# A change to a kernel

A Trainium2 kernel in raw Bass. Each change is traced through the code before it is run; then its result is given, and at the end why.

## The inputs

From the reference program:

~~~python
D_MODEL = 1024
BATCH = 1
SEQ = 256
DEPTH = 2
GRID_W = 64
CTX_LEN = 256
EPS = 1e-6
N_MOD = 9
DN_HEADS = 4
DN_HEAD_DIM = 128
DN_WIDTH = DN_HEADS * DN_HEAD_DIM
CONV_WIDTH = 3
DN_CHUNK = 64
DIFF_HEADS = 4
DIFF_QK_DIM = 64
DIFF_V_DIM = 2 * DIFF_QK_DIM
DIFF_WIDTH = DIFF_HEADS * DIFF_V_DIM
Q_BLOCK = 128
ROPE_BASE = 10000.0
RET_HEADS = 8
RET_KEY_DIM = D_MODEL // RET_HEADS
RET_VALUE_DIM = 2 * RET_KEY_DIM
RET_V_WIDTH = RET_HEADS * RET_VALUE_DIM
RET_CHUNK = 64
D_FF = 2816
N_AB_LAYERS = (DEPTH + 1) // 2
N_RET_LAYERS = DEPTH // 2
AB_SIZES = [DN_WIDTH] * 4 + [2 * DN_HEADS] * 2 + [DIFF_WIDTH] * 3
AB_IN = sum(AB_SIZES)
RET_SIZES = [RET_HEADS * RET_KEY_DIM] * 2 + [RET_V_WIDTH] * 2
RET_IN = sum(RET_SIZES)
kernel_name = "hybrid_deltanet_diffattn_retention_macaron_dit"
F32 = jnp.float32
~~~

The reference program's inputs, by name, type and shape:

~~~text
x: float32 [1, 256, 1024]
c: float32 [1, 1024]
ctx: float32 [1, 256, 1024]
c_ctx: float32 [1024]
ada_w: float32 [2, 1024, 9216]
ada_b: float32 [2, 9216]
norm_w: float32 [2, 3, 1024]
final_norm_w: float32 [1024]
ffn_w_in: float32 [2, 2, 1024, 5632]
ffn_w_out: float32 [2, 2, 2816, 1024]
ab_w_in: float32 [1, 1024, 3600]
ab_conv_w: float32 [1, 3, 1536]
dn_A_log: float32 [1, 2, 4]
dn_dt_bias: float32 [1, 2, 4]
dn_norm_w: float32 [1, 128]
diff_lambda: float32 [1, 4, 64]
diff_subln_w: float32 [1, 128]
ab_w_out: float32 [1, 1024, 1024]
ret_w_in: float32 [1, 1024, 6144]
ret_decay_logit: float32 [1, 2, 8]
ret_w_out: float32 [1, 2048, 1024]
~~~

## The kernel

This version passes the check below. Parts that the changes do not touch are left out, as marked.

~~~python
import math
import numpy as np
import concourse.bass as bass
from concourse import mybir
F32 = mybir.dt.float32
F32R = mybir.dt.float32r
BF16 = mybir.dt.bfloat16
ALU = mybir.AluOpType
ACT = mybir.ActivationFunctionType
AX = mybir.AxisListType
P = 128
D = 1024
KD = D // P
SEQ = 256
T = 2 * SEQ
NT = T // P
FF = 2816
NF = FF // P
FA, FB = 12, 10
DNH, DFH, RH = 4, 4, 8
EPS = 1e-6
LAMBDA_INIT = 0.8 - 0.6 * math.exp(0.0)
NADA = 2 * 9 * KD
CTX, LAT = slice(0, SEQ), slice(SEQ, T)
NEG = -1.0e30
LEVELS = 7
C_ID, C_ONE, C_TRIF, C_TRIB, C_CUTF, C_CUTB, C_ROTD, C_ROTR = range(8)
C_COSD, C_SIND = 8 * P, 8 * P + SEQ
NCONST = 8 * P + 2 * SEQ
# ... lines 30 to 34 left out
    def rotation(size):
        r = np.zeros((P, P))
        h = size // 2
        for o in range(P):
            if o % size < h:
                r[o + h, o] = -1.0
            else:
                r[o - h, o] = 1.0
        return r
    blocks += [rotation(32), rotation(P)]
    f32 = np.float32
    axis = 32
# ... lines 47 to 53 left out
    const = np.concatenate([np.asarray(b, f32) for b in blocks] + [np.cos(ang), np.sin(ang)], axis=1)
# ... lines 55 to 69 left out
    def __init__(self, sem):
        self.sem, self.n, self.i, self.k = sem, 0, 0, 0
    def inc(self, instruction, by=1):
        instruction.then_inc(self.sem, by)
        self.n += by
    def now(self):
        return self.n + self.i * self.k
    def enter(self, i, k):
        self.i, self.k, self.at = i, k, self.n
    def wait_by(self, eng):
        eng.wait_ge(self.sem, self.now())
    def leave(self, rounds):
        assert self.n - self.at == self.k, (self.n, self.at, self.k)
        self.n = self.at + rounds * self.k
        self.i = self.k = 0
def stages(names):
    return {name: n + 1 for n, name in enumerate(names)}
def build(nc, a):
    sems = {}
    def sem(name):
        if name not in sems:
            sems[name] = nc.alloc_semaphore(name)
        return sems[name]
# ... lines 93 to 95 left out
    def put(name, shape, dt=F32, at=None):
        size = int(np.prod(shape[1:])) * (2 if dt == BF16 else 4)
        if at is None:
            at = cursor[0]
            cursor[0] += (size + 31) // 32 * 32
            assert cursor[0] <= end, (name, cursor[0], end)
        return nc.alloc_sbuf_tensor_at(name, shape, dt, offset=at), at
    x, _ = put("x", [P, KD, T])
    h_hi, at_h = put("h_hi", [P, KD, T], F32R)
    h_lo, _ = put("h_lo", [P, KD, T], F32R)
# ... lines 106 to 110 left out
    w_lo[1], _ = put("w_lo1", [P, 2048], F32R)
    ada_w, at_ada = put("ada_w", [P, 2, D])
    silu_c, _ = put("silu_c", [P, 2, D])
    ada_product, _ = put("ada_product", [P, D], BF16)
    at_r = cursor[0]
    cursor[0] += 72 * 1024
    sil, at_sil = put("sil", [P, 2, T])
    prod, at_prod = put("prod", [P, 2, T])
    const, _ = put("const", [P, NCONST])
    mcol, _ = put("mcol", [P, 2, NADA])
    mbias, _ = put("mbias", [P, NADA])
    norm_g, _ = put("norm_g", [P, 7, KD])
    mod, _ = put("mod", [P, 6, 3, 2, KD])
    mod_tmp, _ = put("mod_tmp", [P, 2, KD])
    conv_w, _ = put("conv_w", [P, 12, 3])
    vecs, _ = put("vecs", [P, 8])
    gate_in, _ = put("gate_in", [P, 2, 32])
    small, _ = put("small", [P, 512])
    hid_hi, _ = put("hid_hi", [P, FA, T], F32R, at=at_r)
    hid_lo, _ = put("hid_lo", [P, FA, T], F32R, at=at_r + FA * T * 4)
    KB = 1024
    dn, _ = put("dn", [P, 4, DNH, T], at=at_r)
    df, _ = put("df", [P, 3 * DFH, T], at=at_r + 32 * KB)
    df_v, _ = put("df_v", [P, NT, DFH, P], at=at_r + 56 * KB)
    df_o, _ = put("df_o", [P, NT, DFH, P], at=at_r + 64 * KB)
    k_tok, _ = put("k_tok", [P, NT, DNH, P], at=at_h)
    v_tok, _ = put("v_tok", [P, NT, DNH, P], at=at_h + 8 * KB)
    dn_sq, _ = put("dn_sq", [P, 2, DNH, T], at=at_h + 16 * KB)
    gram_t, delta_t, sys_t, cut_t, inv_n, inv_t, xbuf, v_new, state, k_stage = ([None, None] for _ in range(10))
    spots = [at_r + 32 * KB + 2 * KB * i for i in range(12)] + [at_h + 16 * KB + 2 * KB * i for i in range(8)]
    for d in range(2):
        for buf, name in ((delta_t, "decay_t"), (gram_t, "qk_t"), (sys_t, "sys_t"), (cut_t, "cut_t"),
                          (inv_n, "inv"), (inv_t, "inv_t"), (xbuf, "xbuf"), (v_new, "v_new"),
                          (state, "state"), (k_stage, "k_stage")):
            buf[d], _ = put(f"{name}{d}", [P, DNH, P], at=spots.pop(0))
    levels, _ = put("levels", [P, 2 * LEVELS * P], at=at_ring)
    dn_o, _ = put("dn_o", [P, NT, DNH, P], at=at_ring + 8 * KB)
    y_f, _ = put("y_f", [P, 8, T], at=at_r)
    merge_sq, _ = put("merge_sq", [P, 8, P], at=at_ring + 16 * KB)
    merge_o, _ = put("merge_o", [P, 8, P], at=at_ring + 20 * KB)
    rq, _ = put("rq", [P, RH, SEQ], at=at_r)
    rk, _ = put("rk", [P, RH, T], at=at_r + 8 * KB)
    rv, _ = put("rv", [P, NT, 2 * D], at=at_r + 24 * KB)
    rg, _ = put("rg", [P, 16, SEQ], at=at_r + 56 * KB)
    ry_hi, _ = put("ry_hi", [P, 16, SEQ], F32R, at=at_r + 56 * KB)
    ry_lo, _ = put("ry_lo", [P, 16, SEQ], F32R, at=at_r + 8 * KB)
    rc, _ = put("rc", [P, 12 * SEQ], at=at_ada)
    r_decay = [put(f"r_decay{i}", [P, 4 * SEQ], at=at_h + 4 * KB * i)[0] for i in range(2)]
# ... lines 159 to 161 left out
    r_square, _ = put("r_square", [P, 2 * SEQ], at=at_h + 28 * KB)
    ps = nc.alloc_psum_tensor("ps", [P, 8, 512], F32)
    NRM = 4
    def c_(i):
        return const[:, i * P:(i + 1) * P]
    ident, ones = c_(C_ID), c_(C_ONE)
    def over(ap, n):
        return ap.unsqueeze(1).to_broadcast([P, n, ap.shape[1]])
    def spread(ap, n):
        return ap.unsqueeze(2).to_broadcast([P, ap.shape[1], n])
    runs = []
    def run(name, n, elems, source):
        s0 = sum(r[2] for r in runs)
        runs.append((name, s0, n, elems, source))
    def ffn_runs(j):
        def up(f0):
            return lambda r: a["w_up"][j, bass.ds(f0 + r, 1)].rearrange("a p n -> (a p) n")
        def down(f0, nf):
            return lambda r: a["w_down"][j, bass.ds(r, 1), :, f0 * P:(f0 + nf) * P].rearrange("a p n -> (a p) n")
        run(f"up{j}a", FA, 2048, up(0))
        run(f"down{j}a", KD, FA * P, down(0, FA))
        run(f"up{j}b", FB, 2048, up(FA))
        run(f"down{j}b", KD, FB * P, down(FA, FB))
    def tiles(key, t0):
        return lambda r: a[key][bass.ds(t0 + r, 1)].rearrange("a p n -> (a p) n")
    ffn_runs(0)
# ... lines 188 to 191 left out
    run("about", KD, D, tiles("w_ab_out", 0))
# ... lines 193 to 200 left out
    R = {r[0]: r for r in runs}
    STEPS = sum(r[2] for r in runs)
    ELEMS = [r[3] for r in runs for _ in range(r[2])]
    def walk(eng, name, body, tallies=(), skip=0):
        _, s0, n, _, _ = R[name]
# ... lines 206 to 240 left out
    h_lo_done = sem("h_lo_done")
    ada_ready = [sem(f"ada_ready{i}") for i in range(2)]
    ada_dot = sem("ada_dot")
    loaded = sem("loaded")
    c_silu = sem("c_silu")
    norms = ["n00", "n01", "n02", "n10", "n11", "n12", "fin"]
    chunks_before = {n: KD * i for i, n in enumerate(norms)}
    ups_before = {}
    count = 0
    for j in range(4):
        for part, nf in (("a", FA), ("b", FB)):
            ups_before[f"up{j}{part}"] = count
            count += nf
    RESIDENT = 13
    def sp_program(sp):
        for dst, key in ((x[:], "xT"),):
            sp.dma_start(dst, a[key]).then_inc(loaded, 16)
        sp.dma_start(silu_c[:, 0, :], a["c_ctx"].partition_broadcast(P)).then_inc(loaded, 16)
        sp.dma_start(silu_c[:, 1, :], a["c"][0, :].partition_broadcast(P)).then_inc(loaded, 16)
        for dst, key in ((const[:], "const"), (mbias[:], "mbias"), (norm_g[:], "norm_g"), (conv_w[:], "conv_w"),
                         (vecs[:, 0:1], "dn_norm"), (vecs[:, 1:2], "subln")):
            sp.dma_start(dst, a[key]).then_inc(loaded, 16)
        sp.dma_start(gate_in[:, 0, :], a["a_log"][0, :].partition_broadcast(P)).then_inc(loaded, 16)
        sp.dma_start(gate_in[:, 1, :], a["dt_bias"][0, :].partition_broadcast(P)).then_inc(loaded, 16)
        sp.dma_start(small[:, 0:16], a["ret_decay"][0, :].partition_broadcast(P)).then_inc(loaded, 16)
        sp.dma_start(small[:, 64:320], a["lam"][0, :].partition_broadcast(P)).then_inc(loaded, 16)
        for name, s0, n, elems, source in runs:
            def load(s, slot, r, wait=True):
                if wait:
                    sp.wait_ge(lo_ready, s - 1)
                src = source(r)
                sp.dma_start(w_raw[slot][:, 0:elems], src).then_inc(raw_ready[slot], 16)
            first = 0
            if s0 == 0:
                load(0, 0, 0, wait=False)
                load(1, 1, 1, wait=False)
                first = 2
            m = (n - first) // 2
            if m >= 2:
                with sp.Fori(0, m) as i:
                    for b in range(2):
                        load(s0 + first + 2 * i + b, (s0 + first + b) % 2, first + 2 * i + b)
                first += 2 * m
            for r in range(first, n):
                load(s0 + r, (s0 + r) % 2, r)
        sp.wait_ge(sem("out_ready"), 1)
        sp.dma_start(a["out"], x[:, :, LAT]).then_inc(sem("out_stored"), 16)
        sp.wait_ge(sem("out_stored"), 16)
    ADA = {"start": 16, "f0": 60, "about": 8, "f1": 60}
    ADA_BEFORE_DN = ADA["start"] + ADA["f0"] + 2
    def pool_program(pool):
        def tile(t, slot, wait=True):
            if wait:
                pool.wait_ge(ada_dot, 2 * t - 2)
            pool.dma_start(ada_w[:, slot, :], a["ada"][bass.ds(t, 1)].rearrange("a p n -> (a p) n")) \
                .then_inc(ada_ready[slot], 16)
        tile(0, 0, wait=False)
        tile(1, 1, wait=False)
        with pool.Fori(0, (ADA_BEFORE_DN - 2) // 2) as i:
            for b in range(2):
                tile(2 + 2 * i + b, b)
        pool_deltanet(pool)
        with pool.Fori(0, (NADA - ADA_BEFORE_DN) // 2) as i:
            for b in range(2):
                tile(ADA_BEFORE_DN + 2 * i + b, b)
        pool_retention(pool)
    order_a = Tally(sem("scalar_order"))
    def split_hi(act, s, slot, elems, deferred=False):
        act.wait_ge(raw_ready[slot], 8 * (s - slot) + 16)
        if not (isinstance(s, int) and s < 2):
            act.wait_ge(step_done, s - 1)
        act.activation(w_hi[slot][:, 0:elems], w_raw[slot][:, 0:elems], ACT.Copy).then_inc(hi_ready, 1)
    def act_up(act, name, cols):
        u0 = ups_before[name]
        n = cols.stop - cols.start
        def body(s, slot, r, ahead):
            act.wait_ge(step_done, s + 1)
            act.activation(sil[:, slot, 0:n], ps[:, 2 * slot, cols], ACT.Silu).then_inc(silu_done, 1)
            if ahead:
                split_hi(act, s + 2, slot, ahead)
            act.wait_ge(acc_free, s + 3)
            act.activation(hid_hi[:, bass.ds(r, 1), cols].rearrange("p a n -> p (a n)"), prod[:, slot, 0:n],
                           ACT.Copy).then_inc(hidden_hi, 1)
        walk(act, name, body)
    def act_plain(act, name):
        def body(s, slot, r, ahead):
            if ahead:
                split_hi(act, s + 2, slot, ahead)
        walk(act, name, body)
    def act_square(act, norm, r, slot, cols):
        n = cols.stop - cols.start
        if not (isinstance(r, int) and chunks_before[norm] + r < 2):
            act.wait_ge(ssq_done, chunks_before[norm] + r - 1)
        act.activation(prod[:, slot, 0:n], x[:, bass.ds(r, 1), cols].rearrange("p a n -> p (a n)"),
                       ACT.Square).then_inc(sq_ready, 1)
    warm_root, _ = put("warm_root", [P, 1])
    warmed = sem("warmed")
    def act_down_norm(act, name, norm, cols):
        s0 = R[name][1]
        def body(s, slot, r, ahead):
            if ahead:
                split_hi(act, s + 2, slot, ahead)
            if isinstance(r, int) and r == KD - 1:
                act.activation(warm_root[:], vecs[:, 2:3], ACT.Sqrt).then_inc(warmed, 1)
            act.wait_ge(acc_free, s + 3)
            act_square(act, norm, r, slot, cols)
        walk(act, name, body)
    def act_root(act, norm, t0, scale):
        k = norms.index(norm)
        act.wait_ge(ssq_done, chunks_before[norm] + KD)
        act.activation(small[:, 320 + 16 * k + t0:320 + 16 * k + NT], ps[:, NRM, t0:NT], ACT.Sqrt, bias=vecs[:, 2:3],
                       scale=scale).then_inc(root_done, 1)
    def act_modulate(act, norm):
        k, base_c = norms.index(norm), chunks_before[norm]
        def one(c, b):
            act.wait_ge(normed, base_c + c + 1)
            if not (isinstance(c, int) and base_c + c < 2):
                act.wait_ge(h_lo_done, base_c + c - 1)
            for st, cols in live(norm):
                last = act.activation(sil[:, b, cols], prod[:, b, cols], ACT.Identity,
                                      bias=mod[:, k, 1, st, bass.ds(c, 1)], scale=mod[:, k, 0, st, bass.ds(c, 1)])
            last.then_inc(shifted, 1)
            act.wait_ge(shifted, base_c + c + 1)
            cols = streams_of(norm)
            act.activation(h_hi[:, bass.ds(c, 1), cols].rearrange("p a n -> p (a n)"), sil[:, b, cols],
                           ACT.Copy).then_inc(h_hi_done, 1)
        one(0, 0)
        one(1, 1)
        with act.Fori(0, (KD - 2) // 2) as i:
            for b in range(2):
                one(2 * i + 2 + b, b)
    def streams_of(norm):
        return slice(live(norm)[0][1].start, T)
    def live(norm):
        return ((1, LAT),) if norm in ("n12", "fin") else ((0, CTX), (1, LAT))
    ALL = slice(0, T)
    def scalar_program(act):
        act.wait_ge(loaded, 16 * RESIDENT)
        act.wait_ge(sem("eps_set"), 1)
        split_hi(act, 0, 0, ELEMS[0])
        split_hi(act, 1, 1, ELEMS[1])
        act.activation(silu_c[:], silu_c[:], ACT.Silu).then_inc(c_silu, 1)
        for r in range(KD):
            act_square(act, "n00", r, r % 2, ALL)
        act_root(act, "n00", 0, 1.0 / D)
        act_modulate(act, "n00")
        act_up(act, "up0a", ALL)
        act_plain(act, "down0a")
        act_up(act, "up0b", ALL)
        act_down_norm(act, "down0b", "n01", ALL)
        act_root(act, "n01", 0, 1.0 / D)
        act_modulate(act, "n01")
        act_ab(act)
        act_down_norm(act, "about", "n02", ALL)
        act_root(act, "n02", 0, 1.0 / D)
        act_modulate(act, "n02")
        act_up(act, "up1a", ALL)
        act_plain(act, "down1a")
        act_up(act, "up1b", ALL)
        act_down_norm(act, "down1b", "n10", ALL)
        act_root(act, "n10", 0, 1.0 / D)
        act_modulate(act, "n10")
        act_up(act, "up2a", ALL)
        act_plain(act, "down2a")
        act_up(act, "up2b", ALL)
        act_down_norm(act, "down2b", "n11", ALL)
        act_root(act, "n11", 0, 1.0 / D)
        act_modulate(act, "n11")
        act_ret(act)
        act_down_norm(act, "retout", "n12", LAT)
        act_root(act, "n12", 2, 1.0 / D)
        act_modulate(act, "n12")
        act_up(act, "up3a", LAT)
        act_plain(act, "down3a")
        act_up(act, "up3b", LAT)
        act_down_norm(act, "down3b", "fin", LAT)
        act_root(act, "fin", 2, 1.0 / D)
    order_v = Tally(sem("vector_order"))
    def split_lo(dve, s, slot, elems):
        dve.wait_ge(hi_ready, s + 1)
        dve.tensor_tensor(w_lo[slot][:, 0:elems], w_raw[slot][:, 0:elems], w_hi[slot][:, 0:elems].bitcast(F32),
                          ALU.subtract).then_inc(lo_ready, 1)
    def ada_tile(dve, t, slot):
        dve.wait_ge(ada_ready[slot], 8 * (t - slot) + 16)
        for st in range(2):
            if not (isinstance(t, int) and t == 0 and st == 0):
                dve.wait_ge(ada_dot, 2 * t + st)
            dve.scalar_tensor_tensor(out=ada_product[:], in0=ada_w[:, slot, :], scalar=1.0, in1=silu_c[:, st, :],
                                     op0=ALU.mult, op1=ALU.mult, accum_out=mcol[:, st, bass.ds(t, 1)]) \
               .then_inc(ada_dot, 1)
    ada_next = [0]
    def dve_up(dve, name, cols, ada):
        u0, t0 = ups_before[name], ada_next[0]
        n = cols.stop - cols.start
        def body(s, slot, r, ahead):
            dve.wait_ge(silu_done, u0 + r + 1)
            if not (isinstance(r, int) and u0 + r < 2):
                dve.wait_ge(hidden_lo, u0 + r - 1)
            dve.tensor_tensor(prod[:, slot, 0:n], sil[:, slot, 0:n], ps[:, 2 * slot + 1, cols], ALU.mult) \
               .then_inc(acc_free, 1)
            if ahead:
                split_lo(dve, s + 2, slot, ahead)
            dve.wait_ge(hidden_hi, u0 + r + 1)
            dve.tensor_tensor(hid_lo[:, bass.ds(r, 1), cols].rearrange("p a n -> p (a n)"), prod[:, slot, 0:n],
                              hid_hi[:, bass.ds(r, 1), cols].rearrange("p a n -> p (a n)").bitcast(F32),
                              ALU.subtract).then_inc(hidden_lo, 1)
            for q in range(ada):
                ada_tile(dve, t0 + ada * r + q, (t0 + q) % 2)
        walk(dve, name, body, skip=2)
        ada_next[0] += ada * R[name][2]
    def dve_down(dve, name, norm_gate, streams, ada):
        k, t0 = norms.index(norm_gate), ada_next[0]
        def body(s, slot, r, ahead):
            dve.wait_ge(step_done, s + 1)
            for st, cols in streams:
                xc = x[:, bass.ds(r, 1), cols].rearrange("p a n -> p (a n)")
                last = dve.scalar_tensor_tensor(out=xc, in0=ps[:, 2 * slot, cols],
                                                scalar=mod[:, k, 2, st, bass.ds(r, 1)], in1=xc,
                                                op0=ALU.mult, op1=ALU.add)
            last.then_inc(acc_free, 1)
            if ahead:
                split_lo(dve, s + 2, slot, ahead)
            if ada:
                ada_tile(dve, t0 + r, (t0 + slot + R[name][1]) % 2)
        walk(dve, name, body)
        ada_next[0] += R[name][2] if ada else 0
    def dve_mod(dve, norm):
        k = norms.index(norm)
        t = 3 * KD * k
        def bias(m):
            return over(mbias[:, t + m * KD:t + (m + 1) * KD], 2)
        dve.wait_ge(ada_dot, 2 * (t + 3 * KD)) if norm != "n00" else None
        order_v.inc(dve.tensor_tensor(mod_tmp[:], mcol[:, :, t + KD:t + 2 * KD], bias(1), ALU.add))
        order_v.wait_by(dve)
        order_v.inc(dve.scalar_tensor_tensor(out=mod[:, k, 0], in0=mod_tmp[:], scalar=1.0,
                                             in1=over(norm_g[:, k, :], 2), op0=ALU.add, op1=ALU.mult))
        dve.tensor_tensor(mod[:, k, 1], mcol[:, :, t:t + KD], bias(0), ALU.add).then_inc(mod_ready, 1)
        order_v.wait_by(dve)
    def dve_gate(dve, norm):
        k = norms.index(norm)
        t = 3 * KD * k + 2 * KD
        dve.wait_ge(ada_dot, 2 * (t + KD))
        order_v.inc(dve.tensor_tensor(mod_tmp[:], mcol[:, :, t:t + KD], over(mbias[:, t:t + KD], 2), ALU.add))
        order_v.wait_by(dve)
        order_v.inc(dve.tensor_scalar(mod[:, k, 2], mod_tmp[:], 1.0 if k % 3 == 1 else 0.5, None, ALU.mult))
        order_v.wait_by(dve)
    def dve_rstd(dve, norm, t0):
        k = norms.index(norm)
        root = small[:, 320 + 16 * k:320 + 16 * k + NT]
        inv = small[:, 328 + 16 * k:328 + 16 * k + NT]
        dve.wait_ge(root_done, k + 1)
        dve.wait_ge(acc_free, 2)
        order_v.inc(dve.reciprocal(inv[:, t0:NT], root[:, t0:NT]))
        order_v.wait_by(dve)
        for t in range(t0, NT):
            last = dve.tensor_scalar(sil[:, 0, t * P:(t + 1) * P], ident, inv[:, t:t + 1], None, ALU.mult)
        last.then_inc(diag_done, 1)
    def dve_modulate(dve, norm):
        base_c, cols = chunks_before[norm], streams_of(norm)
        dve.wait_ge(rstd_done, norms.index(norm) + 1)
        dve.wait_ge(mod_ready, norms.index(norm) + 1)
        def flat(ap, c):
            return ap[:, bass.ds(c, 1), cols].rearrange("p a n -> p (a n)")
        def normalise(c, b):
            if not (isinstance(c, int) and base_c + c < 2):
                dve.wait_ge(shifted, base_c + c - 1)
            dve.tensor_tensor(prod[:, b, cols], flat(x, c), ps[:, NRM, cols], ALU.mult).then_inc(normed, 1)
        def lo_part(c, b):
            dve.wait_ge(h_hi_done, base_c + c + 1)
            dve.tensor_tensor(flat(h_lo, c), sil[:, b, cols], flat(h_hi, c).bitcast(F32), ALU.subtract) \
               .then_inc(h_lo_done, 1)
        normalise(0, 0)
        normalise(1, 1)
        with dve.Fori(0, (KD - 2) // 2) as i:
            for b in range(2):
                lo_part(2 * i + b, b)
                normalise(2 * i + 2 + b, b)
        lo_part(KD - 2, 0)
        lo_part(KD - 1, 1)
        dve.wait_ge(h_lo_done, base_c + KD)
    BOTH = ((0, CTX), (1, LAT))
    ONLY = ((1, LAT),)
    def vector_program(dve):
        dve.memset(vecs[:, 2:3], EPS).then_inc(sem("eps_set"), 1)
        for slot in range(2):
            dve.memset(sil[:, slot], 0.0).then_inc(acc_free, 1)
        split_lo(dve, 0, 0, ELEMS[0])
        split_lo(dve, 1, 1, ELEMS[1])
        dve.wait_ge(loaded, 16 * RESIDENT)
        order_v.inc(dve.tensor_scalar(vecs[:, 1:2], vecs[:, 1:2], 1.0 - LAMBDA_INIT, None, ALU.mult))
        dve.wait_ge(c_silu, 1)
        with dve.Fori(0, ADA["start"] // 2) as i:
            for b in range(2):
                dve.wait_ge(ada_ready[b], 16 * (i + 1))
                for st in range(2):
                    dve.scalar_tensor_tensor(out=ada_product[:], in0=ada_w[:, b, :], scalar=1.0,
                                             in1=silu_c[:, st, :], op0=ALU.mult, op1=ALU.mult,
                                             accum_out=mcol[:, st, bass.ds(2 * i + b, 1)]).then_inc(ada_dot, 1)
                    dve.wait_ge(ada_dot, 4 * i + 2 * b + st + 1)
        ada_next[0] = ADA["start"]
        dve.wait_ge(ada_dot, 2 * ADA["start"])
        dve_mod(dve, "n00")
        dve_rstd(dve, "n00", 0)
        dve_modulate(dve, "n00")
        dve_up(dve, "up0a", ALL, 2)
        dve_gate(dve, "n00")
        dve_down(dve, "down0a", "n00", BOTH, 1)
        dve_up(dve, "up0b", ALL, 2)
        dve_down(dve, "down0b", "n00", BOTH, 1)
        dve_mod(dve, "n01")
        dve_rstd(dve, "n01", 0)
        dve_modulate(dve, "n01")
        dve_ab(dve)
        dve_gate(dve, "n01")
        dve_down(dve, "about", "n01", BOTH, 1)
        dve_mod(dve, "n02")
        dve_rstd(dve, "n02", 0)
        dve_modulate(dve, "n02")
        dve_gate(dve, "n02")
# ... lines 560 to 563 left out
        dve_mod(dve, "n10")
        dve_rstd(dve, "n10", 0)
        dve_modulate(dve, "n10")
        dve_gate(dve, "n10")
# ... lines 568 to 571 left out
        dve_mod(dve, "n11")
        dve_rstd(dve, "n11", 0)
        dve_modulate(dve, "n11")
        dve_ret(dve)
# ... lines 576 to 590 left out
        last.then_inc(sem("out_ready"), 1)
    def products(pe, out, slot, off, nk, rhs_hi, rhs_lo, first=True, last=True):
        for k in range(nk):
            hi = w_hi[slot][:, off + k * P:off + (k + 1) * P]
            lo = w_lo[slot][:, off + k * P:off + (k + 1) * P]
            pe.matmul(out, lo, rhs_hi(k), start=first and k == 0, stop=False)
            pe.matmul(out, hi, rhs_lo(k), start=False, stop=False)
            mm = pe.matmul(out, hi, rhs_hi(k), start=False, stop=last and k == nk - 1)
        return mm
    def pe_ready(pe, s):
        pe.wait_ge(lo_ready, s + 1)
        pe.wait_ge(acc_free, s + 1)
    def pair_products(pe, s, slot, cols, norm=None):
        pe_ready(pe, s)
        for k in range(KD if norm else 0):
            pe.wait_ge(h_lo_done, chunks_before[norm] + k + 1)
            for u in range(2):
                mm = products(pe, ps[:, 2 * slot + u, cols], slot, u * D + k * P, 1, lambda _: h_hi[:, k, cols],
                              lambda _: h_lo[:, k, cols], k == 0, k == KD - 1)
        for u in range(0 if norm else 2):
            mm = products(pe, ps[:, 2 * slot + u, cols], slot, u * D, KD,
                          lambda k: h_hi[:, k, cols], lambda k: h_lo[:, k, cols])
        mm.then_inc(step_done, 1)
    def pe_pairs(pe, name, cols, norm=None):
        def body(s, slot, r, ahead):
            pair_products(pe, s, slot, cols, norm if isinstance(r, int) and r == 0 else None)
        walk(pe, name, body, skip=2)
    def pe_ssq(pe, norm, r, slot, t0):
        pe.wait_ge(sq_ready, chunks_before[norm] + r + 1)
        off = t0 * P
        for t in range(t0, NT):
            mm = pe.matmul(ps[:, NRM, t:t + 1], prod[:, slot, t * P - off:(t + 1) * P - off], ones[:, 0:1],
                           start=isinstance(r, int) and r == 0 and t == t0,
                           stop=isinstance(r, int) and r == KD - 1, skip_group_check=True)
        mm.then_inc(ssq_done, 1)
    def pe_down(pe, name, nk, hi, lo, cols, norm=None, up=None, t0=0, ready=None):
        s0 = R[name][1]
        def body(s, slot, r, ahead):
            pe_ready(pe, s)
            if up and isinstance(r, int) and r == 0:
                pe.wait_ge(hidden_lo, up - 1)
            off = s
            for k in range(nk):
                if up and isinstance(r, int) and r == 0 and k == nk - 1:
                    pe.wait_ge(hidden_lo, up)
                if ready and isinstance(r, int) and r == 0:
                    ready(k)
                whi = w_hi[slot][:, k * P:(k + 1) * P]
                wlo = w_lo[slot][:, k * P:(k + 1) * P]
                pe.matmul(ps[:, 2 * slot, cols], wlo, hi(k), start=k == 0, stop=False)
                pe.matmul(ps[:, 2 * slot, cols], whi, lo(k), start=False, stop=False)
                mm = pe.matmul(ps[:, 2 * slot, cols], whi, hi(k), start=False, stop=k == nk - 1)
            mm.then_inc(step_done, 1)
            if norm and not (isinstance(r, int) and r == 0):
                pe_ssq(pe, norm, r - 1, 1 - slot, t0)
        walk(pe, name, body, skip=2)
        if norm:
            pe_ssq(pe, norm, KD - 1, (s0 + KD - 1) % 2, t0)
    def pe_rstd(pe, norm, t0):
        pe.wait_ge(diag_done, norms.index(norm) + 1)
        pe.matmul(ps[:, NRM, t0 * P:T], ones, sil[:, 0, t0 * P:T], start=True, stop=True).then_inc(rstd_done, 1)
    def pe_ffn(pe, j, cols, of, norm, t0):
        for part, nf in (("a", FA), ("b", FB)):
            name = f"up{j}{part}"
            pe_pairs(pe, name, cols, norm=of if part == "a" else None)
            pe_down(pe, f"down{j}{part}", nf, lambda k: hid_hi[:, k, cols], lambda k: hid_lo[:, k, cols], cols,
                    norm=norm if part == "b" else None, up=ups_before[name] + nf, t0=t0)
    def tensor_program(pe):
        pe.wait_ge(loaded, 16 * RESIDENT)
        for r in range(KD):
            pe_ssq(pe, "n00", r, r % 2, 0)
        pe_rstd(pe, "n00", 0)
        pe_ffn(pe, 0, ALL, "n00", "n01", 0)
        pe_rstd(pe, "n01", 0)
        pe_ab(pe)
        pe_down(pe, "about", KD, lambda k: h_hi[:, k, :], lambda k: h_lo[:, k, :], ALL, norm="n02")
        pe_rstd(pe, "n02", 0)
        pe_ffn(pe, 1, ALL, "n02", "n10", 0)
        pe_rstd(pe, "n10", 0)
        pe_ffn(pe, 2, ALL, "n10", "n11", 0)
        pe_rstd(pe, "n11", 0)
        pe_ret(pe)
        pe_down(pe, "retout", 16, lambda k: ry_hi[:, k, :], lambda k: ry_lo[:, k, :], LAT, norm="n12", t0=2,
                ready=lambda k: pe.wait_ge(r_lo, k // 2 + 1))
        pe_rstd(pe, "n12", 2)
        pe_ffn(pe, 3, LAT, "n12", "fin", 2)
        pe_rstd(pe, "fin", 2)
    dnf = dn[:].rearrange("p a h t -> p (a h) t")
    S_AB = R["ab"][1]
    gates, _ = put("gates", [P, 12, 32])
    ab_tok, G_Y, G_ABS, G_EXP, G_S, G_S2, G_POLY, G_OUT = (gates[:, n, :] for n in range(8))
    log_decay, beta, g_tmp = gates[:, 8, :], gates[:, 9, :], gates[:, 10, :]
    ab_raw, _ = put("ab_raw", [P, NT, 16])
    qk_inv, _ = put("qk_inv", [P, 2, NT, 4], at=at_ring + 26 * KB)
    qk_root, _ = put("qk_root", [P, 2, NT, 4], at=at_ring + 27 * KB)
    dsm, _ = put("dsm", [P, 2, 6, 4])
    la_stage, _ = put("la_stage", [P, 2, 4])
    attn_s, _ = put("attn_s", [P, 16])
    merge_s, _ = put("merge_s", [P, NT, 24], at=at_ring + 24 * KB)
# ... lines 690 to 715 left out
    def act_softplus(act, n, use):
        act.wait_ge(abs_ready, use)
        act.activation(G_EXP[:, 0:n], G_ABS[:, 0:n], ACT.Exp, scale=-1.0).then_inc(exp_ready, 1)
# ... lines 719 to 724 left out
    ATTN = [(h, qt, SEQ if qt < 2 else T) for h in range(DFH) for qt in range(NT)]
    S_DIFF_END = R["conv"][1]
# ... lines 727 to 846 left out
    def act_conv(act):
        def body(s, slot, r, ahead):
            act.wait_ge(step_done, s + 1)
            if not (isinstance(r, int) and r == 0):
                act.wait_ge(conv_out, r)
            for u in range(2):
                act.activation(prod[:, u, :], ps[:, 2 * slot + u, :], ACT.Copy,
                               scale=conv_w[:, bass.ds(2 * r + u, 1), 1:2].rearrange("p a b -> p (a b)")) \
                   .then_inc(conv_center, 1)
            if ahead:
                split_hi(act, s + 2, slot, ahead)
            act.wait_ge(acc_free, s + 3)
            act.activation(dnf[:, bass.ds(2 * r, 2), :], prod[:], ACT.Silu).then_inc(conv_out, 1)
        walk(act, "conv", body, skip=2)
        def z_body(s, slot, r, ahead):
            if r == 0:
                split_hi(act, s + 2, slot, ahead)
            act.wait_ge(acc_free, s + 3)
            act.activation(dnf[:, 12 + 2 * r:14 + 2 * r, :], prod[:], ACT.Silu).then_inc(conv_out, 1)
        walk(act, "z", z_body)
    def dve_conv(dve):
# ... lines 868 to 883 left out
        def z_body(s, slot, r, ahead):
            dve.wait_ge(step_done, s + 1)
            dve.wait_ge(conv_out, 6 + r)
            dve.tensor_copy(prod[:], ps[:, 2 * slot:2 * slot + 2, :]).then_inc(acc_free, 1)
            if r == 0:
                split_lo(dve, s + 2, slot, ahead)
        walk(dve, "z", z_body)
    def pe_ab16(pe):
        s, slot = S_AB, S_AB % 2
# ... lines 893 to 975 left out
    PE_ST = stages(["G", "KK", "QK", "X0"] + inverse + ["W", "V", "O", "S"])
    ACT_ST = stages(["GC", "EG", "EL", "EC", "DEC", "DC"] + [f"X{l}" for l in range(1, LEVELS)] + ["WN"])
    DVE_ST = stages(["CUT", "DSUB", "SYS", "QKM", "M0", "T0", "U0", "M1"]
# ... lines 979 to 984 left out
    CUTS, TRIS = (C_CUTF, C_CUTB), (C_TRIF, C_TRIB)
    LAST = (P - 1, 0)
    def need(eng, which, table, d, it, stage):
        eng.wait_ge(which[d], it * len(table) + table[stage])
    def chunk(d, stream, b):
        return 2 * stream + (b if d == 0 else 1 - b)
    def heads(buf):
        return buf[:].rearrange("p h d -> p (h d)")
    def joined(ap, l, side):
        return ap.rearrange("p (n s b) -> p n s b", s=2, b=1 << l)[:, :, side, :]
    def bank(n, d):
        return ps[:, 2 * n + d, :]
    def bank4(n, d):
        return bank(n, d).rearrange("p (h d) -> p h d", h=4)
    def pool_deltanet(pool):
        pool.wait_ge(k_feat_done, NT)
        pool.wait_ge(gates_ready, 1)
        for stream in range(2):
            for b in range(2):
                it = 2 * stream + b
                for d in range(2):
                    tt = chunk(d, stream, b)
                    if it:
                        pool.wait_ge(dn_dve[d], it * len(DVE_ST))
                    pool.tensor_copy(k_stage[d][:], dn[:, 1, :, bass.ds(tt * P, P)]).then_inc(staged[d], 1)
                    pool.tensor_copy(la_stage[:, d, :], log_decay[:, bass.ds(tt * 8 + 4 * d, 4)]).then_inc(staged[d], 1)
    def pe_deltanet(pe):
        pe.wait_ge(qk_inverse, 1)
# ... lines 1013 to 1107 left out
                def beta_of(d, h):
                    return beta[:, bass.ds(chunk(d, stream, b) * 8 + 4 * d + h, 1)]
# ... lines 1110 to 1176 left out
    def dve_mask(dve, d, l):
        m = levels[:, (d * LEVELS + l) * P:(d * LEVELS + l + 1) * P]
        dve.tensor_tensor(cut_t[d][:], sys_t[d][:], over(m, 4), ALU.mult).then_inc(dn_dve[d], 1)
# ... lines 1180 to 1224 left out
    def pe_merge(pe):
        for t in range(NT):
            pe.wait_ge(merge_scaled, t + 1)
            if t >= 2:
                pe.wait_ge(merge_dn, t - 1)
                pe.wait_ge(merge_df, t - 1)
            for h in range(8):
                mm = pe.transpose(ps[:, 2 * (t % 2) + h // 4, (h % 4) * P:(h % 4 + 1) * P], merge_o[:, h, :], ident)
            mm.then_inc(merge_turned, 1)
        pe.wait_ge(y_lo_done, KD)
        pe.wait_ge(merge_df, NT)
    def pe_ab(pe):
        pe_pairs(pe, "diff", ALL, norm="n01")
        pe_diff(pe)
        pe_pairs(pe, "conv", ALL)
        pe_pairs(pe, "z", ALL)
        pe_ab16(pe)
        pe_gates(pe)
        pe_deltanet(pe)
        pe_merge(pe)
    def act_ab(act):
        act_plain(act, "diff")
        act_diff(act)
        act_conv(act)
        act_gates(act)
        act_deltanet(act)
        act_merge(act)
        act.wait_ge(merge_dn, NT)
        for s in (S_AB + 1, S_AB + 2):
            split_hi(act, s, s % 2, ELEMS[s])
    def dve_ab(dve):
        def body(s, slot, r, ahead):
            dve.wait_ge(step_done, s + 1)
            dve.tensor_copy(df[:, bass.ds(2 * r, 2), :], ps[:, 2 * slot:2 * slot + 2, :]).then_inc(acc_free, 1)
            if ahead:
                split_lo(dve, s + 2, slot, ahead)
# ... lines 1261 to 1272 left out
    lg, _ = put("lg", [P, 32])
    rs, _ = put("rs", [P, 2, 6])
# ... lines 1275 to 1279 left out
    LEAD, LAG = 1, 2
    def head_slots(eng, body):
        def straight(h):
            body(h, h % 2, lambda g: 0 <= h + g < RH)
        for h in range(-LEAD, LAG):
            straight(h)
        with eng.Fori(0, (RH - LEAD - LAG) // 2) as i:
            for b in range(2):
                body(2 * i + LAG + b, b, lambda g: True)
        for h in range(LAG + (RH - LEAD - LAG) // 2 * 2, RH + LAG):
            straight(h)
    sil2 = [sil[:, i, :].rearrange("p (a t) -> p a t", a=2) for i in range(2)]
    prod2 = [prod[:, i, :].rearrange("p (a t) -> p a t", a=2) for i in range(2)]
    S_RQ, S_RV, S_RG = R["retq"][1], R["retv"][1], R["retg"][1]
    COS_R, SIN_R = rc[:, 10 * SEQ:11 * SEQ], rc[:, 11 * SEQ:12 * SEQ]
    def pool_retention(pool):
        pool.wait_ge(ada_dot, 2 * NADA)
        pool.dma_start(rc[:], a["ret_tables"]).then_inc(tables_ready, 16)
        pool.wait_ge(rroped, 8)
        pool.wait_ge(step_done, S_RG + 8)
        with pool.Fori(0, RH // 2) as i:
            for b in range(2):
                pool.tensor_copy(r_kst[b][:], rk[:, bass.ds(2 * i + b, 1), :].rearrange("p a t -> p (a t)")) \
                    .then_inc(r_staged, 1)
            pool.wait_ge(r_scores, 2 * i + 2)
    def pe_rotate(pe, s, slot, r):
        pe.wait_ge(acc_free, s + 3)
        pe.matmul(ps[:, 5 + slot, :], c_(C_ROTR), sil[:, slot, :], start=True, stop=True).then_inc(rrot, 1)
    def pe_ret(pe):
        def lagged(name, cols, follow):
            s0, n = R[name][1], R[name][2]
            def body(s, slot, r, ahead):
                pair_products(pe, s, slot, cols, "n11" if name == "retq" and isinstance(r, int) and r == 0 else None)
                if not (isinstance(r, int) and r == 0):
                    follow(s - 1, 1 - slot, r - 1)
            walk(pe, name, body, skip=2)
            follow(s0 + n - 1, (s0 + n - 1) % 2, n - 1)
        lagged("retq", LAT, lambda s, slot, r: pe_rotate(pe, s, slot, r))
        lagged("retk", ALL, lambda s, slot, r: pe_rotate(pe, s, slot, r))
        def turn_v(s, slot, r):
            pe.wait_ge(acc_free, s + 3)
            if not (isinstance(r, int) and r == 0):
                pe.wait_ge(v_placed, r)
            else:
                pe.wait_ge(rroped, 8)
            for u in range(2):
                for t in range(NT):
                    mm = pe.transpose(ps[:, 5 + t // 2, (t % 2) * 256 + u * P:(t % 2) * 256 + (u + 1) * P],
                                      sil[:, u, t * P:(t + 1) * P], ident)
            mm.then_inc(v_turned, 1)
# ... lines 1330 to 1363 left out
        def v_body(s, slot, r, ahead):
            if ahead:
                split_hi(act, s + 2, slot, ahead)
            if not (isinstance(r, int) and r == 0):
                place_v(r - 1)
        def place_v(r):
            act.wait_ge(v_turned, r + 1)
            act.activation(rv[:, :, bass.ds(r * 256, 256)],
                           ps[:, 5:7, :].rearrange("p b (t n) -> p (b t) n", t=2), ACT.Copy).then_inc(v_placed, 1)
        walk(act, "retv", v_body, skip=2)
        place_v(7)
        def g_body(s, slot, r, ahead):
            if ahead:
                split_hi(act, s + 2, slot, ahead)
            act.wait_ge(acc_free, s + 3)
            act.activation(rg[:, bass.ds(2 * r, 2), :], sil2[0 if slot == S_RG % 2 else 1], ACT.Silu) \
               .then_inc(g_placed, 1)
# ... lines 1381 to 1412 left out
        def rope(r, slot, out, total):
            dve.wait_ge(rrot, total + r + 1)
            dve.tensor_tensor(prod2[slot], ps[:, 5 + slot, :].rearrange("p (a t) -> p a t", a=2), over(SIN_R, 2), ALU.mult)
            order_v.inc(dve.tensor_tensor(out, sil2[slot], over(COS_R, 2), ALU.mult))
            order_v.wait_by(dve)
            dve.tensor_tensor(out, out, prod2[slot], ALU.add).then_inc(rroped, 1)
        def q_out(r):
            return rq[:, bass.ds(2 * r, 2), :]
        def k_out(r):
            return rk[:, bass.ds(2 * r, 2), LAT]
# ... lines 1423 to 1425 left out
            def body(s, slot, r, ahead):
                dve.wait_ge(step_done, s + 1)
                if name == "retk":
                    dve.tensor_copy(rk[:, bass.ds(2 * r, 2), CTX], ps[:, 2 * slot:2 * slot + 2, CTX])
                dve.tensor_copy(sil2[slot], ps[:, 2 * slot:2 * slot + 2, LAT]).then_inc(acc_free, 1)
                if ahead:
                    split_lo(dve, s + 2, slot, ahead)
                if r >= 1:
                    rope(r - 1, 1 - slot, out(r - 1), total)
# ... lines 1435 to 1438 left out
        def v_body(s, slot, r, ahead):
            dve.wait_ge(step_done, s + 1)
            if not (isinstance(r, int) and r == 0):
                dve.wait_ge(v_turned, r)
            else:
                dve.wait_ge(rroped, 8)
            dve.tensor_copy(sil[:], ps[:, 2 * slot:2 * slot + 2, :]).then_inc(acc_free, 1)
            if ahead:
                split_lo(dve, s + 2, slot, ahead)
        walk(dve, "retv", v_body, skip=2)
        def g_body(s, slot, r, ahead):
            dve.wait_ge(step_done, s + 1)
            if isinstance(r, int) and r == 0:
                dve.wait_ge(v_turned, 8)
            if not (isinstance(r, int) and r < 2):
                dve.wait_ge(g_placed, r - 1)
            dve.tensor_copy(sil2[0 if slot == S_RG % 2 else 1], ps[:, 2 * slot:2 * slot + 2, LAT]).then_inc(acc_free, 1)
            if ahead:
                split_lo(dve, s + 2, slot, ahead)
# ... lines 1458 to 1498 left out
    with nc.Block() as block:
        @block.sync
        def _(sp):
            sp_program(sp)
        @block.gpsimd
        def _(pool):
            pool_program(pool)
        @block.scalar
        def _(act):
            scalar_program(act)
        @block.vector
        def _(dve):
            vector_program(dve)
        @block.tensor
        def _(pe):
            tensor_program(pe)
def lay_out(x, c, ctx, c_ctx, ada_w, ada_b, norm_w, final_norm_w, ffn_w_in, ffn_w_out, ab_w_in, ab_conv_w,
            dn_A_log, dn_dt_bias, dn_norm_w, diff_lambda, diff_subln_w, ab_w_out, ret_w_in, ret_decay_logit,
            ret_w_out):
    def columns(w, n):
        k = w.shape[0] // P
        return w.reshape(k, P, n, P).transpose(2, 1, 0, 3).reshape(n, P, k * P)
    def pairs(w, n):
        return columns(w, n).reshape(n // 2, 2, P, -1).transpose(0, 2, 1, 3).reshape(n // 2, P, -1)
    const, levels, ret = constants()
    tokens = np.concatenate([ctx[0], x[0]], axis=0)
    w = ab_w_in[0]
    return {
        "xT": tokens.T.reshape(KD, P, T).transpose(1, 0, 2),
        "c": c, "c_ctx": c_ctx,
        "ada": ada_w.transpose(0, 2, 1).reshape(NADA, P, D),
        "mbias": ada_b.reshape(NADA, P).T,
        "norm_g": np.concatenate([norm_w.reshape(6, D), final_norm_w[None]]).reshape(7, KD, P).transpose(2, 0, 1),
        "w_up": ffn_w_in.reshape(4, KD, P, 2, NF, P).transpose(0, 4, 2, 3, 1, 5).reshape(4, NF, P, 2 * D),
        "w_down": ffn_w_out.reshape(4, NF, P, KD, P).transpose(0, 3, 2, 1, 4).reshape(4, KD, P, FF),
        "w_ab": np.concatenate([pairs(w[:, 2064:3600], 12), pairs(w[:, 0:2048], 16)]),
        "w_ab16": w[:, 2048:2064].reshape(KD, P, 16).transpose(1, 0, 2).reshape(P, KD * 16),
        "w_ab_out": columns(ab_w_out[0], KD),
        "w_ret": pairs(ret_w_in[0], 48),
        "w_ret_out": columns(ret_w_out[0], KD),
        "conv_w": ab_conv_w[0].reshape(3, 12, P).transpose(2, 1, 0),
        "dn_norm": dn_norm_w.reshape(P, 1), "subln": diff_subln_w.reshape(P, 1),
        "a_log": np.tile(dn_A_log.reshape(1, 8), (1, NT)), "dt_bias": np.tile(dn_dt_bias.reshape(1, 8), (1, NT)),
        "ret_decay": ret_decay_logit.reshape(1, 16), "lam": diff_lambda.reshape(1, 256),
        "const": const, "levels": levels, "ret_tables": ret,
    }
def kernel(**inputs):
    from concourse import bacc
    from concourse.bass_utils import run_bass_kernel_spmd
    arrays = {k: np.ascontiguousarray(v) for k, v in lay_out(**{k: np.asarray(v) for k, v in inputs.items()}).items()}
    nc = bacc.Bacc("TRN2", target_bir_lowering=False, num_devices=1)
    aps = {}
    for name, v in arrays.items():
        aps[name] = nc.dram_tensor(f"in_{name}", v.shape, mybir.dt.from_np(v.dtype), kind="ExternalInput").ap()
    aps["out"] = nc.dram_tensor("out_y", (P, KD, SEQ), F32, kind="ExternalOutput").ap()
# ... lines 1554 to 1558 left out
~~~

## The check

Each version is built for the chip and then run in the instruction-level simulator with its race detector on. The run must end, and the outputs must be finite and agree with the reference within bounds. A version can fail by a data race, a semaphore race, a deadlock, NaN or inf, wrong values, a read of memory that it has not written, or a refusal by the build. The simulator fills memory that was never written with NaN and refuses most reads of bytes that still belong to an earlier tile.

## Change 1, to the kernel above

~~~diff
--- before.py
+++ after.py
@@ -128,6 +128,8 @@
     small, _ = put("small", [P, 512])
     hid_hi, _ = put("hid_hi", [P, FA, T], F32R, at=at_r)
     hid_lo, _ = put("hid_lo", [P, FA, T], F32R, at=at_r + FA * T * 4)
+    ada0, _ = put("ada0", [P, KD, 2 * D], at=at_r)
+    c_cols = small[:, 440:440 + 2 * KD]
     KB = 1024
     dn, _ = put("dn", [P, 4, DNH, T], at=at_r)
     df, _ = put("df", [P, 3 * DFH, T], at=at_r + 32 * KB)
@@ -251,13 +253,17 @@
         for part, nf in (("a", FA), ("b", FB)):
             ups_before[f"up{j}{part}"] = count
             count += nf
-    RESIDENT = 13
+    RESIDENT = 11
+    ADA_START = 2 * KD
+    c_loaded, x_loaded = sem("c_loaded"), sem("x_loaded")
+    ada0_ready, ada0_done = [sem(f"ada0_ready{k}") for k in range(KD)], sem("ada0_done")
     def sp_program(sp):
-        for dst, key in ((x[:], "xT"),):
-            sp.dma_start(dst, a[key]).then_inc(loaded, 16)
+        sp.dma_start(c_cols, a["c_cols"]).then_inc(c_loaded, 16)
+        sp.dma_start(x[:], a["xT"]).then_inc(x_loaded, 16)
+        sp.dma_start(const[:], a["const"]).then_inc(x_loaded, 16)
         sp.dma_start(silu_c[:, 0, :], a["c_ctx"].partition_broadcast(P)).then_inc(loaded, 16)
         sp.dma_start(silu_c[:, 1, :], a["c"][0, :].partition_broadcast(P)).then_inc(loaded, 16)
-        for dst, key in ((const[:], "const"), (mbias[:], "mbias"), (norm_g[:], "norm_g"), (conv_w[:], "conv_w"),
+        for dst, key in ((mbias[:], "mbias"), (norm_g[:], "norm_g"), (conv_w[:], "conv_w"),
                          (vecs[:, 0:1], "dn_norm"), (vecs[:, 1:2], "subln")):
             sp.dma_start(dst, a[key]).then_inc(loaded, 16)
         sp.dma_start(gate_in[:, 0, :], a["a_log"][0, :].partition_broadcast(P)).then_inc(loaded, 16)
@@ -286,19 +292,20 @@
         sp.wait_ge(sem("out_ready"), 1)
         sp.dma_start(a["out"], x[:, :, LAT]).then_inc(sem("out_stored"), 16)
         sp.wait_ge(sem("out_stored"), 16)
-    ADA = {"start": 16, "f0": 60, "about": 8, "f1": 60}
-    ADA_BEFORE_DN = ADA["start"] + ADA["f0"] + 2
+    ADA_BEFORE_DN = ADA_START + 60 + 2
     def pool_program(pool):
         def tile(t, slot, wait=True):
             if wait:
                 pool.wait_ge(ada_dot, 2 * t - 2)
-            pool.dma_start(ada_w[:, slot, :], a["ada"][bass.ds(t, 1)].rearrange("a p n -> (a p) n")) \
+            pool.dma_start(ada_w[:, slot, :], a["ada"][bass.ds(t - ADA_START, 1)].rearrange("a p n -> (a p) n")) \
                 .then_inc(ada_ready[slot], 16)
-        tile(0, 0, wait=False)
-        tile(1, 1, wait=False)
-        with pool.Fori(0, (ADA_BEFORE_DN - 2) // 2) as i:
+        for k in range(KD):
+            pool.dma_start(ada0[:, k, :], a["ada0"][k]).then_inc(ada0_ready[k], 16)
+        tile(ADA_START, 0, wait=False)
+        tile(ADA_START + 1, 1, wait=False)
+        with pool.Fori(0, (ADA_BEFORE_DN - ADA_START - 2) // 2) as i:
             for b in range(2):
-                tile(2 + 2 * i + b, b)
+                tile(ADA_START + 2 + 2 * i + b, b)
         pool_deltanet(pool)
         with pool.Fori(0, (NADA - ADA_BEFORE_DN) // 2) as i:
             for b in range(2):
@@ -375,14 +382,17 @@
         return ((1, LAT),) if norm in ("n12", "fin") else ((0, CTX), (1, LAT))
     ALL = slice(0, T)
     def scalar_program(act):
-        act.wait_ge(loaded, 16 * RESIDENT)
+        act.wait_ge(c_loaded, 16)
+        act.activation(c_cols, c_cols, ACT.Silu).then_inc(c_silu, 1)
         act.wait_ge(sem("eps_set"), 1)
-        split_hi(act, 0, 0, ELEMS[0])
-        split_hi(act, 1, 1, ELEMS[1])
-        act.activation(silu_c[:], silu_c[:], ACT.Silu).then_inc(c_silu, 1)
+        act.wait_ge(x_loaded, 32)
         for r in range(KD):
             act_square(act, "n00", r, r % 2, ALL)
         act_root(act, "n00", 0, 1.0 / D)
+        act.wait_ge(loaded, 16 * RESIDENT)
+        act.activation(silu_c[:], silu_c[:], ACT.Silu).then_inc(c_silu, 1)
+        split_hi(act, 0, 0, ELEMS[0])
+        split_hi(act, 1, 1, ELEMS[1])
         act_modulate(act, "n00")
         act_up(act, "up0a", ALL)
         act_plain(act, "down0a")
@@ -421,10 +431,9 @@
         dve.tensor_tensor(w_lo[slot][:, 0:elems], w_raw[slot][:, 0:elems], w_hi[slot][:, 0:elems].bitcast(F32),
                           ALU.subtract).then_inc(lo_ready, 1)
     def ada_tile(dve, t, slot):
-        dve.wait_ge(ada_ready[slot], 8 * (t - slot) + 16)
+        dve.wait_ge(ada_ready[slot], 8 * (t - ADA_START - slot) + 16)
         for st in range(2):
-            if not (isinstance(t, int) and t == 0 and st == 0):
-                dve.wait_ge(ada_dot, 2 * t + st)
+            dve.wait_ge(ada_dot, 2 * t + st)
             dve.scalar_tensor_tensor(out=ada_product[:], in0=ada_w[:, slot, :], scalar=1.0, in1=silu_c[:, st, :],
                                      op0=ALU.mult, op1=ALU.mult, accum_out=mcol[:, st, bass.ds(t, 1)]) \
                .then_inc(ada_dot, 1)
@@ -524,24 +533,20 @@
         dve.memset(vecs[:, 2:3], EPS).then_inc(sem("eps_set"), 1)
         for slot in range(2):
             dve.memset(sil[:, slot], 0.0).then_inc(acc_free, 1)
+        dve.wait_ge(x_loaded, 32)
+        dve_rstd(dve, "n00", 0)
         split_lo(dve, 0, 0, ELEMS[0])
         split_lo(dve, 1, 1, ELEMS[1])
         dve.wait_ge(loaded, 16 * RESIDENT)
         order_v.inc(dve.tensor_scalar(vecs[:, 1:2], vecs[:, 1:2], 1.0 - LAMBDA_INIT, None, ALU.mult))
-        dve.wait_ge(c_silu, 1)
-        with dve.Fori(0, ADA["start"] // 2) as i:
-            for b in range(2):
-                dve.wait_ge(ada_ready[b], 16 * (i + 1))
-                for st in range(2):
-                    dve.scalar_tensor_tensor(out=ada_product[:], in0=ada_w[:, b, :], scalar=1.0,
-                                             in1=silu_c[:, st, :], op0=ALU.mult, op1=ALU.mult,
-                                             accum_out=mcol[:, st, bass.ds(2 * i + b, 1)]).then_inc(ada_dot, 1)
-                    dve.wait_ge(ada_dot, 4 * i + 2 * b + st + 1)
-        ada_next[0] = ADA["start"]
-        dve.wait_ge(ada_dot, 2 * ADA["start"])
+        dve.wait_ge(ada0_done, 1)
+        dve.tensor_copy(mcol[:, :, 0:ADA_START],
+                        ps[:, 5, 0:2 * ADA_START].rearrange("p (n s) -> p s n", s=2)).then_inc(ada_dot, 2 * ADA_START)
+        ada_next[0] = ADA_START
+        dve.wait_ge(ada_dot, 2 * ADA_START)
         dve_mod(dve, "n00")
-        dve_rstd(dve, "n00", 0)
         dve_modulate(dve, "n00")
+        dve.wait_ge(c_silu, 2)
         dve_up(dve, "up0a", ALL, 2)
         dve_gate(dve, "n00")
         dve_down(dve, "down0a", "n00", BOTH, 1)
@@ -656,9 +661,17 @@
             pe_down(pe, f"down{j}{part}", nf, lambda k: hid_hi[:, k, cols], lambda k: hid_lo[:, k, cols], cols,
                     norm=norm if part == "b" else None, up=ups_before[name] + nf, t0=t0)
     def tensor_program(pe):
-        pe.wait_ge(loaded, 16 * RESIDENT)
+        pe.wait_ge(x_loaded, 32)
         for r in range(KD):
             pe_ssq(pe, "n00", r, r % 2, 0)
+        pe.wait_ge(c_silu, 1)
+        for k in range(KD):
+            pe.wait_ge(ada0_ready[k], 16)
+            for n in range(ADA_START):
+                mm = pe.matmul(ps[:, 5, 2 * n:2 * n + 2], ada0[:, k, n * P:(n + 1) * P],
+                               c_cols[:, 2 * k:2 * k + 2], start=k == 0 and n == 0, stop=k == KD - 1,
+                               skip_group_check=True)
+        mm.then_inc(ada0_done, 1)
         pe_rstd(pe, "n00", 0)
         pe_ffn(pe, 0, ALL, "n00", "n01", 0)
         pe_rstd(pe, "n01", 0)
@@ -1526,7 +1539,9 @@
     return {
         "xT": tokens.T.reshape(KD, P, T).transpose(1, 0, 2),
         "c": c, "c_ctx": c_ctx,
-        "ada": ada_w.transpose(0, 2, 1).reshape(NADA, P, D),
+        "ada": ada_w.transpose(0, 2, 1).reshape(NADA, P, D)[2 * KD:],
+        "ada0": ada_w[0, :, 0:2 * D].reshape(KD, P, 2 * D),
+        "c_cols": np.stack([c_ctx.reshape(KD, P), c.reshape(KD, P)], axis=-1).transpose(1, 0, 2).reshape(P, 2 * KD),
         "mbias": ada_b.reshape(NADA, P).T,
         "norm_g": np.concatenate([norm_w.reshape(6, D), final_norm_w[None]]).reshape(7, KD, P).transpose(2, 0, 1),
         "w_up": ffn_w_in.reshape(4, KD, P, 2, NF, P).transpose(0, 4, 2, 3, 1, 5).reshape(4, NF, P, 2 * D),
~~~

### Trace

1. The hunks in order.
   - Buffers: `ada0` [P, 8, 2048] F32 at `at_r`; `c_cols` = `small[:, 440:456]`.
   - Semaphores: `RESIDENT` goes 13 to 11; new `c_loaded`, `x_loaded`, eight `ada0_ready`, `ada0_done`.
   - SP: `x` and `const` loads leave `loaded`, and a `c_cols` load is added.
   - Pool: eight loads into `ada0`, and tiles now start at 16 with source index `t - ADA_START`.
   - ACT: Silu of `c_cols` first, n00 squares and root next, then the `loaded` wait, Silu of `silu_c` and the splits.
   - `ada_tile`: wait values rebased, guard for t = 0 removed.
   - DVE: `dve_rstd` moved to the front, the 16-tile loop replaced by one copy from PSUM bank 5, a `c_silu` wait added.
   - PE: 128 small matmuls into bank 5.
   - `lay_out`: `ada` loses 16 tiles, and `ada0` and `c_cols` are added.

2. Space and aliasing. `ada0` takes 8·2048·4 = 65536 bytes per partition inside the 73728-byte region, so the cursor does not move. Can a later writer of `at_r` overtake the PE reads? The first printed one is `hid_hi` in `act_up`, behind `act.wait_ge(step_done, s + 1)`. `step_done` first rises on a PE matmul issued after all the `ada0` matmuls, and the Trainium skill's TensorE page states that matmuls complete in program order. `hid_lo` follows `hidden_hi`. Both are ordered.

3. `small`. Loads fill 0:16 and 64:320. Roots use 320+16k to 324+16k and inverses 328+16k to 332+16k; at k = 6 the last column is 427. Columns 440:456 are clear of all of these. Is `act_root` for n00, now ahead of the `loaded` wait, in conflict with the `lam` DMA? It writes 320:324 and the DMA ends at 320, so the bytes are disjoint. `vecs[:, 2:3]` is read after `eps_set`, and the DMAs write only columns 0 and 1. Any use of 440:456 in left-out lines is not visible.

4. Load counts. `loaded` now gets 2 broadcasts, 5 from the list, and 4 of `a_log`, `dt_bias`, `ret_decay` and `lam`: 11, which equals `RESIDENT`. `x_loaded` gets two DMAs of 16 and every waiter asks for the full 32, so partial completions cannot satisfy it. `c_loaded` has one DMA and a wait of 16.

5. Removed wait on PE. `pe.wait_ge(loaded, ...)` becomes `x_loaded` 32. The first PE work reads `prod` (by `sq_ready`), `ones` and `ident` from `const`, and `c_cols`. All come under `x_loaded` or `c_silu`. Later work depends on DVE, which itself waits for `loaded` before `dve_mod`.

6. `c_silu`. ACT increments it twice in program order. PE waits for 1, met only by the `c_cols` activation, since the second comes later on a strict FIFO queue. DVE waits for 2 before `dve_up`, where `ada_tile` first reads `silu_c`. The `silu_c` Silu itself sits after `loaded`.

7. Matmuls. For k = 0, n = 0, start clears the has_written bits of bank 5. For k = 0, n = 1..15, columns 2n:2n+2 have clear bits and overwrite. For k = 1..7 every column accumulates. At k = 7, n = 15 the destination is columns 30:32. Does any later start wipe a partial sum? Only the first matmul has start, and no other printed one targets bank 5 at this stage. Operands are SBUF fp32, stationary [128,128] and moving [128,2], output fp32 PSUM: legal. The last matmul raises `ada0_done`, covering the group.

8. Values. `ada0[k]` holds rows kP+p of `ada_w[0]`, columns 0:2048. The matmul gives output partition m = sum over rows of `ada_w[0][row, nP+m]` times silu(c), the same value as old tile n. `c_cols` column 2k+s is c_ctx for s = 0 and c for s = 1, matching `silu_c[:, 0]` and `silu_c[:, 1]`. The copy view `"p (n s) -> p s n"` yields [P, 2, 16] and lands on `mcol[:, s, n]`.

9. Bank conflicts. DVE reads bank 5 after `ada0_done`, while PE next runs `pe_rstd` in bank 4. ACT reads bank 4 in `act_root` after `ssq_done` 8, while PE writes bank 5. `pe_rstd` writes bank 4 only after `diag_done`, which follows `root_done`. Different banks or ordered in each case. Later bank 5 use comes after the "n01" stage, behind DVE increments issued after the copy.

10. `ada_dot`. The copy adds 32, where the old loop added 16·2. Is a compute increment of 32 legal? The Trainium skill's overview says compute semaphores increment by 1. Printed `Tally.inc` passes a `by` amount through, yet no printed use exceeds 1. No printed line shows a refusal, so this stays a residual risk. No waiter needs an intermediate value: the smallest is 32, in `ada_tile` t = 16, and the Pool wait of 34.

11. Pool and `ada_tile` by hand. Tiles 16 and 17 load unguarded into slots 0 and 1. At t = 16, `ada_ready[0]` wait is 16; at t = 17, slot 1, 16; at t = 18, slot 0, 32. Pool tile 18 waits for `ada_dot` 34, which is tile 16's two products. The loop runs (78−16−2)/2 = 30 trips, up to tile 77, wait 152. The second loop has (144−78)/2 = 33 trips and ends at tile 143, source 127 of 128, in bounds. With t0 = 16, slot parity agrees. The dropped t = 0 guard is never needed.

12. Cycles. DVE: memsets, `x_loaded`, `root_done`, `acc_free` 2 (its own), then `hi_ready`. ACT reaches the root needing only `c_loaded`, `x_loaded`, `eps_set`, `ssq_done`, then `loaded` and `raw_ready`. PE needs `sq_ready`, `c_silu` 1 and DMA completions, then `diag_done`, already given by DVE. SP's step 2 load waits for `lo_ready` 1, after all resident loads are issued. Nothing closes a loop.

13. Moved `dve_rstd`. `ident` is under `x_loaded`, `inv` under `order_v.wait_by`, and `sil` slot 0 after `acc_free` 2. ACT overwrites `sil` in `act_modulate` only after `normed`, which follows `rstd_done`. `normalise` overwrites `prod` after `rstd_done`, hence after the ssq reads. `mcol` reads in `dve_mod` follow the wait for `ada_dot` 32.

14. Names. The `ADA` dict is removed; no printed use remains, though lines of `vector_program` are left out. `dram_tensor` is created for every array, so `ada0` and `c_cols` exist.

15. Weighing. No fault follows from the printed lines. The riskiest new access is `ada0` sharing `at_r` with the hidden buffers, closed by `act.wait_ge(step_done, s + 1)`. Residual doubts are the increment of 32 and unseen users of `ADA`. The forecast is that the version passes.

Verdict before the run: it passes the check (chance of passing: 87 in 100).

### Result

The version passed the check.

## Why change 1 passed

A near version failed with a semaphore race:

~~~text
SemaphoreRace: PE (I-7770) waits for semaphore $126 ada0_ready >= 16, which can be met by Pool (I-881) (incremented it to 16) and also by Pool (I-888) (incremented it to 128): on hardware the wait may pass after either.
~~~

From that version to this one:

~~~diff
--- before.py
+++ after.py
@@ -257,5 +257,5 @@
     ADA_START = 2 * KD
     c_loaded, x_loaded = sem("c_loaded"), sem("x_loaded")
-    ada0_ready, ada0_done = sem("ada0_ready"), sem("ada0_done")
+    ada0_ready, ada0_done = [sem(f"ada0_ready{k}") for k in range(KD)], sem("ada0_done")
     def sp_program(sp):
         sp.dma_start(c_cols, a["c_cols"]).then_inc(c_loaded, 16)
@@ -301,5 +301,5 @@
                 .then_inc(ada_ready[slot], 16)
         for k in range(KD):
-            pool.dma_start(ada0[:, k, :], a["ada0"][k]).then_inc(ada0_ready, 16)
+            pool.dma_start(ada0[:, k, :], a["ada0"][k]).then_inc(ada0_ready[k], 16)
         tile(ADA_START, 0, wait=False)
         tile(ADA_START + 1, 1, wait=False)
@@ -667,5 +667,5 @@
         pe.wait_ge(c_silu, 1)
         for k in range(KD):
-            pe.wait_ge(ada0_ready, 16 * (k + 1))
+            pe.wait_ge(ada0_ready[k], 16)
             for n in range(ADA_START):
                 mm = pe.matmul(ps[:, 5, 2 * n:2 * n + 2], ada0[:, k, n * P:(n + 1) * P],
~~~

The easiest break is the eight `ada0` loads that Pool issues back to back. PE waits for each slice separately, so that it can start on slice k before the rest arrive.

The near version gave all eight one semaphore, with `pe.wait_ge(ada0_ready, 16 * (k + 1))`. The message names the first wait, `ada0_ready >= 16`: Pool (I-881) raised it to 16 and Pool (I-888) to 128, and the wait may pass after either. 128 is 8·16. Which slice's load each id is, the message does not say; likely the first and the last.

The deciding rule is in the message and in the Trainium skill's DMA page. A DMA's 16 comes from engines that finish independently, so increments from two DMAs in flight can mix in one count. A 16 on a shared counter therefore does not prove that slice 0 has landed.

This version has `ada0_ready[k]`, raised only by `pool.dma_start(ada0[:, k, :], a["ada0"][k])`, and `pe.wait_ge(ada0_ready[k], 16)` asks for its whole total. `x_loaded` takes two DMAs on one semaphore safely, because every waiter asks for 32, its full total; `loaded` is likewise awaited at 11·16 = 176. The chip was not run.

The trace in hindsight. The forecast was right. One detail of step 5 is false: the first PE work reads `ones` from `const` but not `ident`, which DVE reads in `dve_rstd`. Nothing rests on it, since both readers wait for `x_loaded` 32. Steps 2 to 13 close aliasing, counts, accumulation, banks and cycles, but none tests the place where the near version failed. Step 1 lists "eight `ada0_ready`", and step 4 applies the full-total rule to `x_loaded` and `c_loaded` without carrying it to the `ada0` loads; step 12 only mentions "DMA completions". Step 15 calls the `at_r` sharing the riskiest access.

The result settles that the build and the checker accept the compute increment of 32 in step 10, and that no unseen use of `ADA` in step 14 stops the build. It does not settle the increment on a chip. Steps 3 and 14 left unseen lines open.

To carry over. When a change issues several DMAs together and a consumer waits for them one at a time, check that each wait has its own semaphore; one shared semaphore is safe only where each increment that a wait does not count is ordered after that wait or after the increments that it counts, or where the wait asks for the total of all DMAs on it.
